# A change to a kernel

A Trainium2 kernel in Tile. Each change is traced through the code before it is run; then its result is given, and at the end why.

## The inputs

From the reference program:

~~~python
D_MODEL = 1024
BATCH = 1
SEQ = 1024
DEPTH = 1
GRID_W = 64
D_MIX = 2 * D_MODEL
SSM_HEADS = 16
SSM_HEAD_DIM = 64
D_SSM = SSM_HEADS * SSM_HEAD_DIM
SSM_GROUPS = 2
HEADS_PER_GROUP = SSM_HEADS // SSM_GROUPS
D_STATE = 128
D_CONV = 5
CHUNK = 128
CONV_DIM = D_SSM + 2 * SSM_GROUPS * D_STATE
NA_HEADS = 16
NA_HEAD_DIM = 64
D_NA = NA_HEADS * NA_HEAD_DIM
NA_MAX_ROWS = 8
NA_COLS = 16
D_FF = 4 * D_MODEL
PROJ_DIM = D_SSM + CONV_DIM + 2 * SSM_HEADS + 3 * D_NA
EPS = 1e-5
kernel_name = "hymba_ssd_natten_sqrelu_block"
_drawn_inputs = setup_inputs
def setup_inputs(seed: int = 0) -> dict:
    key = jax.random.key(seed)
    ks = jax.random.split(key, 20)
    f32 = jnp.float32
    L = DEPTH
    nrm = lambda k, shape, s: jax.random.normal(k, shape, f32) * s
    dt0 = jnp.exp(jax.random.uniform(ks[4], (L, 2, SSM_HEADS), f32, np.log(1e-3), np.log(1e-1)))
    dt_bias = dt0 + jnp.log(-jnp.expm1(-dt0))
    a_log = jnp.log(jax.random.uniform(ks[5], (L, 2, SSM_HEADS), f32, 1.0, 16.0))
    return {
        "x": jax.random.normal(ks[0], (BATCH, SEQ, D_MODEL), f32),
        "norm_mix_w": 1.0 + nrm(ks[1], (L, D_MODEL), 0.02),
        "w_in": nrm(ks[2], (L, D_MODEL, PROJ_DIM), D_MODEL ** -0.5),
        "conv_w": nrm(ks[3], (L, D_CONV, CONV_DIM), D_CONV ** -0.5),
        "conv_b": nrm(ks[6], (L, CONV_DIM), 0.02),
        "dt_bias_fwd": dt_bias[:, 0],
        "dt_bias_bwd": dt_bias[:, 1],
        "a_log_fwd": a_log[:, 0],
        "a_log_bwd": a_log[:, 1],
        "d_skip": 1.0 + nrm(ks[7], (L, SSM_HEADS), 0.02),
        "ssm_norm_w": 1.0 + nrm(ks[8], (L, D_SSM), 0.02),
        "q_norm_w": 1.0 + nrm(ks[9], (L, NA_HEAD_DIM), 0.02),
        "k_norm_w": 1.0 + nrm(ks[10], (L, NA_HEAD_DIM), 0.02),
        "rel_pos_bias": nrm(ks[11], (L, NA_HEADS, 2 * NA_MAX_ROWS - 1, 2 * NA_COLS - 1), 0.1),
        "w_out": nrm(ks[12], (L, D_MIX, D_MODEL), D_MIX ** -0.5),
        "norm_mlp_w": 1.0 + nrm(ks[13], (L, D_MODEL), 0.02),
        "w_mlp_in": nrm(ks[14], (L, D_MODEL, D_FF), D_MODEL ** -0.5),
        "w_mlp_out": nrm(ks[15], (L, D_FF, D_MODEL), D_FF ** -0.5),
    }
def setup_inputs(seed=0):
    import zlib
    import numpy as np
    out = dict(_drawn_inputs(seed))
    spreads = {}
    factors = {'norm_mix_w': 2.885,
     'conv_b': 2.881,
     'd_skip': 8.0,
     'ssm_norm_w': 5.012,
     'q_norm_w': 8.0,
     'k_norm_w': 8.0,
     'rel_pos_bias': 6.867,
     'norm_mlp_w': 3.349}
    for name, (base, spread) in spreads.items():
        noise = np.random.default_rng([zlib.crc32(name.encode()), seed]).standard_normal(out[name].shape)
        drawn = base * np.exp(spread * noise) if base else spread * noise
        out[name] = __import__('jax').numpy.asarray(drawn.astype(out[name].dtype))
    for name, factor in factors.items():
        out[name] = (out[name] * factor).astype(out[name].dtype)
    return out
~~~

## The kernel

This version passes the check below. Parts that the changes do not touch are left out, as marked.

~~~python
from contextlib import ExitStack, contextmanager, nullcontext
from functools import partial
import numpy as np
import concourse.bass as bass
import concourse.tile as tile
from concourse import mybir
from concourse._compat import with_exitstack
F32 = mybir.dt.float32
F32R = mybir.dt.float32r
BF16 = mybir.dt.bfloat16
I32 = mybir.dt.int32
AF = mybir.ActivationFunctionType
# ... lines 13 to 15 left out
P = 128
T = 1024
D = 1024
NT = T // P
KD = D // P
# ... lines 21 to 62 left out
        self.reads, self.writes, self.size, self.name = reads, writes, size, name
        self.due, self.after, self.behind, self.new, self.since = due, [], [], [], since
        self.late = late
        self.start = self.end = None
class Plan:
    MARGIN = {"PE": 0.9, "ACT": 0.25, "DVE": 0.25, "POOL": 0.25, "SP": 0.25}
# ... lines 69 to 80 left out
    def task(self, eng, cost, emit, reads=(), writes=(), due=None, size=0, name="", since=-1e3, late=0.0):
        t = Task(eng, cost, emit, list(reads), list(writes), due, size, name, since, late)
        for b in t.reads + t.writes:
            root = b.root
            if isinstance(root.made, Task) and root.made is not t:
                t.behind.append(root.made)
            if root.made is None:
                root.made = t
                if root.tag:
                    t.new.append(root)
                    self.asked[root.tag].append(root)
            for u in root.users if b is root else b.users + root.whole:
                if u is not t and u not in t.after:
                    if b in t.writes or any(w.meets(b) for w in u.writes):
                        t.after.append(u)
            for users in (root.users, root.whole if b is root else b.users):
                if t not in users:
                    users.append(t)
        self.tasks.append(t)
        return t
    def begin(self, moved, **free):
        self.moved, self.free, self.lanes = moved, free, [-1e3] * 8
    def follow(self, other):
        zero = other.free["PE"]
# ... lines 105 to 107 left out
    def order(self):
# ... lines 109 to 118 left out
        while todo:
            best = None
            for t in todo:
                at = self.ready(t, free, lanes)
                if at is None:
                    continue
# ... lines 125 to 148 left out
        at = max(free[e], t.since, lanes[0] if t.size else -1e3)
# ... lines 150 to 216 left out
):
    nc = tc.nc
    mul, add, sub = ALU.mult, ALU.add, ALU.subtract
    cp = ctx.enter_context(tc.tile_pool(name="cp", bufs=1))
    wp = ctx.enter_context(tc.tile_pool(name="wp", bufs=1))
    ps = ctx.enter_context(tc.tile_pool(name="ps", bufs=1, space=PSUM))
    dr = ctx.enter_context(tc.tile_pool(name="dr", bufs=1, space=DRAM))
    phase = {}
    def enter_phase(ph, i, mm, extra):
# ... lines 226 to 228 left out
        phase["mm"] = mm
        phase["v"] = 4 - mm
# ... lines 231 to 238 left out
    def ps_mm(name="mm"):
        return phase["ps"].tile([P, 512], F32, tag="mm", name=name, bufs=phase["mm"])
    def ps_tp(name="tp"):
        return ps.tile([P, 512], F32, tag="tp", name=name, bufs=2)
    def ps_s(name="s"):
        return ps.tile([P, 512], F32, tag="s", name=name, bufs=2)
    def ps_v(name="v"):
        return phase["ps"].tile([P, 512], F32, tag="v", name=name, bufs=phase["v"])
# ... lines 247 to 274 left out
    def split_raw(raw, lo_eng, n=1024):
        pool = phase["w"][phase["n"] % len(phase["w"])]
        phase["n"] += 1
        hi, lo = (
# ... lines 279 to 281 left out
        split_to((hi[:, 0:n], lo[:, 0:n]), raw[:, 0:n], lo_eng)
        return hi, lo
    def load_w(view, lo_eng, n=1024):
        return split_raw(load_raw(view, n), lo_eng, n)
    def load_w_nat(src, r0, nk, c0, lo_eng):
        tiles = []
        for k2 in range(nk // 2):
            v = src[r0 + 256 * k2 : r0 + 256 * (k2 + 1), c0 : c0 + 512]
            tiles.append(load_w(v.rearrange("(a p) f -> p a f", p=P), lo_eng))
        def get(k):
            hi, lo = tiles[k // 2]
            s = slice((k % 2) * 512, (k % 2) * 512 + 512)
            return hi[:, s], lo[:, s]
        return get
    def load_w_col(src, c0, n, lo_eng):
        v = src[:, c0 : c0 + n]
        hi, lo = load_w(v.rearrange("(k p) f -> p k f", p=P), lo_eng, KD * n)
        def get(k):
            s = slice(k * n, (k + 1) * n)
            return hi[:, s], lo[:, s]
        return get
    def mm3(pt, ah, al, bh, bl, first, last):
        nc.tensor.matmul(pt, lhsT=ah, rhs=bh, start=first, stop=False)
        nc.tensor.matmul(pt, lhsT=ah, rhs=bl, start=False, stop=False)
        return nc.tensor.matmul(pt, lhsT=al, rhs=bh, start=False, stop=last)
# ... lines 307 to 309 left out
    def split_from_psum(hi, lo, src, scalar=None):
        if scalar is None:
            top = nc.scalar.activation(hi, src, AF.Copy)
            nc.vector.tensor_tensor(lo, src, hi.bitcast(F32), op=sub)
        else:
            top = nc.scalar.activation(hi, src, AF.Copy, scale=scalar)
            nc.vector.scalar_tensor_tensor(
                lo, src, scalar, hi.bitcast(F32), op0=mul, op1=sub
# ... lines 318 to 324 left out
    def inv_rms(pool, ss, n, width, tag):
        r = pool.tile([P, width], F32, tag=tag, name=tag, bufs=2)
        nc.gpsimd.tensor_scalar(r, ss, 1.0 / n, EPS, op0=mul, op1=add)
        nc.gpsimd.tensor_tensor(r, r, half[:, 0:width], op=ALU.pow)
        return r
    def load_task(plan, size, out, src, reads=(), writes=(), **more):
# ... lines 331 to 340 left out
    def pair_loads(plan, p, after=()):
        Buf, part, task = plan.buf, plan.part, plan.task
# ... lines 343 to 367 left out
        if p < 2:
            kls[p] = Buf(f"kl{i}"), []
            for j in range(2):
                half_, whole = part(kls[p][0]), kls[p][0]
                kls[p][1].append(half_)
                task("POOL", 1.0, partial(lambda j, b: nc.gpsimd.memset(b.t[HD * (1 - j) : HD * (2 - j), j].bitcast(F32), 0.0), j, whole), writes=[half_], name="kl0", **free)
        kl, klp = kls[i]
        for j in range(2):
            hp = slice(HD * j, HD * j + HD)
# ... lines 377 to 388 left out
        Buf, part = plan.buf, plan.part
# ... lines 390 to 393 left out
    def y_half(plan, f, h, yh, yl, done=(), due=None):
        Buf, part, task = plan.buf, plan.part, plan.task
        load_task(
            plan,
            256,
            lambda: yl.t.bitcast(F32),
            lambda: y_dr[f, :, 4 * h : 4 * h + 4].rearrange("p c e -> p (c e)"),
            reads=done,
            writes=[yl],
            name="yl",
        )
        pt, col = Buf("tp"), pcol[:, 72 + f : 73 + f]
        def turn():
            for j in range(4):
                s = slice(j * P, (j + 1) * P)
                nc.tensor.transpose(pt.t[:, s], yl.t.bitcast(F32)[:, s], ident)
        def low():
            nc.vector.scalar_tensor_tensor(yl.t, pt.t, col, yh.t.bitcast(F32), op0=mul, op1=sub)
        task("PE", 0.44, turn, reads=[yl], writes=[pt], due=due, name="pty")
        task("ACT", 0.69, lambda: nc.scalar.activation(yh.t, pt.t, AF.Copy, scale=col), reads=[pt], writes=[yh], name="yh")
        task("DVE", 0.76, low, reads=[pt, yh], writes=[yl], due=None if due is None else due + 6, name="yl")
    def out_weights(plan, part_, h, k2, due=None):
        Buf, task = plan.buf, plan.task
        raw, w = Buf("raw"), Buf("w")
        r0 = 512 * part_ + 256 * k2
        def load():
            raw.t = wp.tile([P, 1024], F32, tag="wraw", name="wraw", bufs=2)
            nc.sync.dma_start(
                raw.t.rearrange("p (a f) -> p a f", a=2),
                w_out[0][r0 : r0 + 256, 512 * h : 512 * h + 512].rearrange("(a p) f -> p a f", p=P),
            )
        def high():
            w.t = [wp.tile([P, 1024], F32R, tag=t, name=t, bufs=3) for t in ("wh", "wl")]
            nc.scalar.activation(w.t[0], raw.t, AF.Copy)
        def low():
            nc.gpsimd.tensor_tensor(w.t[1], raw.t, w.t[0].bitcast(F32), op=sub)
        task("SP", 0.45, load, writes=[raw], size=512, name="raw")
        task("ACT", 1.06, high, reads=[raw], writes=[w], name="wh")
        task("POOL", 2.42, low, reads=[raw], writes=[w], due=due, name="wl")
        return w
# ... lines 434 to 436 left out
    with ExitStack() as ph:
# ... lines 438 to 456 left out
        with ExitStack() as p0:
# ... lines 458 to 469 left out
            for h in range(2):
                ts = range(4 * h, 4 * h + 4)
                for g in range(2):
                    s = slice(g * 512, (g + 1) * 512)
# ... lines 474 to 485 left out
                for k in range(KD):
                    pt = (ps_tp, ps_s)[k % 2]("ptn")
                    for j, t in enumerate(ts):
# ... lines 489 to 491 left out
                    d = (slice(None), k, slice(h * 512, (h + 1) * 512))
# ... lines 493 to 498 left out
                s = slice(4 * h, 4 * h + 4)
                nc.gpsimd.tensor_scalar(rcol[:, s], ssq[:, s], 1.0 / D, EPS, op0=mul, op1=add)
# ... lines 501 to 529 left out
        def proj_col(get, m, h, pt):
            for k in range(KD):
                wh, wl = get(k)
                s = (slice(None), k, slice(h * 512, (h + 1) * 512))
                mm3(pt[0:m, :], wh, wl, hTh[s], hTl[s], k == 0, k == KD - 1)
# ... lines 535 to 538 left out
        with ExitStack() as px:
            qp = px.enter_context(tc.tile_pool(name="qp", bufs=2, side="right", reuse_waits="tile"))
            def decays():
# ... lines 542 to 551 left out
                for h in range(2):
                    pt = ps_mm("pdt")
                    s = slice(h * 512, (h + 1) * 512)
                    for k in range(KD):
                        for i, ht in enumerate((hTh, hTl)):
# ... lines 557 to 565 left out
                    nc.vector.tensor_tensor(g, g, from_blocks(pt[32:64, :]), op=add)
# ... lines 567 to 586 left out
                nc.vector.tensor_tensor(
# ... lines 588 to 590 left out
                    op=add,
# ... lines 592 to 599 left out
                nc.vector.tensor_scalar(tt, u, 2.0, None, op0=add)
# ... lines 601 to 606 left out
                for n in (15, 13, 11, 9, 7, 5, 3):
                    nc.vector.scalar_tensor_tensor(pl, pl, 1.0 / n, t2, op0=add, op1=mul)
                nc.vector.scalar_tensor_tensor(pl, pl, 1.0, tt, op0=add, op1=mul)
                nc.vector.tensor_scalar(xr, xr, 0.0, None, op0=ALU.max)
                nc.vector.scalar_tensor_tensor(dt, pl, 2.0, xr, op0=mul, op1=add)
# ... lines 612 to 655 left out
            def conv(ft, ub):
# ... lines 657 to 666 left out
                for k in range(1, 5):
                    nc.vector.scalar_tensor_tensor(
                        acc, ub[:, k : k + T], tap(k), acc, op0=mul, op1=add
# ... lines 670 to 675 left out
                for g in range(2):
# ... lines 677 to 687 left out
                    else:
                        s = (slice(None), slice(4 * g, 4 * g + 4), ft - 8)
# ... lines 690 to 706 left out
        plan = Plan(
            {"mm": 3, "tp": 2, "s": 2, "v": 1, "w": 4, "raw": 4, "hl": 2, "qn": 2, "sq": 2, "rq": 2}
            | {t[0]: t[1] for t in SCAN_TILES + LENT_TILES}
            | {"rb": 2}
            | {"q0": 1, "k0": 1, "kl0": 1, "v0": 1}
# ... lines 712 to 714 left out
        make = {
            "mm": lambda: ps_mm("pq"),
            "tp": lambda: ps_tp("ptq"),
# ... lines 718 to 730 left out
        Buf, part, task = plan.buf, plan.part, plan.task
# ... lines 732 to 745 left out
        W = {}
# ... lines 747 to 749 left out
        def weights(j):
            for k in range(4):
# ... lines 752 to 767 left out
                task("DVE", 1.7, partial(low, nc.vector), reads=[raw], writes=[w], name="wl")
# ... lines 769 to 771 left out
        Z = {(g, b): Buf(None) for g in range(2) for b in range(NT)}
        def piece(j, b):
            k = 8 * j + b
            pt, rt = Buf("mm"), rcol[:, b : b + 1]
            s = slice(b * P, (b + 1) * P)
            for i in range(KD):
                def products(i=i):
                    hi, lo = W[j, i // 2].t
                    w = slice((i % 2) * 512, (i % 2) * 512 + 512)
                    mm3(pt.t, hTh[:, i, s], hTl[:, i, s], hi[:, w], lo[:, w], i == 0, i == KD - 1)
                task("PE", 0.682, products, reads=[W[j, i // 2]], writes=[pt], due=when(k) + i * 0.69, name="piece")
            if j < 2:
                zs = Buf("sz")
                task("ACT", 0.69, lambda: nc.scalar.activation(zs.t, pt.t, AF.Silu, scale=rt), reads=[pt], writes=[zs], name="silu")
                task("AQ", 0.5, lambda: nc.scalar.dma_start(szb[:, b, :, j * 512 : j * 512 + 512], zs.t), reads=[zs], writes=[Z[j, b]], size=256, due=when(k + 3), name="zst")
                return
            g, hl = (j - 2) // 3, Buf("rb" if j == 7 else "hl")
            if kind(j) == "v":
# ... lines 790 to 792 left out
                task("ACT", 0.69, lambda: nc.scalar.activation(halves()[0], h8(pt.t), AF.Copy, scale=rt), reads=[pt], writes=[hl], name="hi")
                task("DVE", 0.75, lambda: nc.vector.scalar_tensor_tensor(halves()[1], h8(pt.t), rt, halves()[0].bitcast(F32), op0=mul, op1=sub), reads=[pt], writes=[hl], name="lo")
                task("AQ", 0.4, lambda: nc.scalar.dma_start(v_dr[b, :, 8 * g : 8 * g + 8], halves_all(hl)), reads=[hl], writes=put_away(j), size=700, due=when(k + 4), name="hlst")
                return
            qn, sq, rq, tp = Buf("qn"), Buf("sq"), Buf("rq"), Buf("tp")
# ... lines 798 to 800 left out
            task("DVE", 0.68, lambda: nc.vector.tensor_reduce(sq.t, h8(qn.t), axis=mybir.AxisListType.X, op=add), reads=[qn], writes=[sq], name="sq")
            task("POOL", 2.15, lambda: inv_rms_to(rq.t, sq.t, HD), reads=[sq], writes=[rq], name="rq")
            task("DVE", 0.76, lambda: nc.vector.scalar_tensor_tensor(h8(qn.t), h8(pt.t), rt, hb(rq.t), op0=mul, op1=mul), reads=[pt, rq], writes=[qn], name="scale")
            def turn():
                for i in range(4):
                    nc.tensor.transpose(tp.t[:, i * P : (i + 1) * P], qn.t[:, i * P : (i + 1) * P], ident)
            task("PE", 0.44, turn, reads=[qn], writes=[tp], due=when(k + 3), name="turn")
            hi, lo = (lambda: hl.t[:, 0:512]), (lambda: hl.t[:, 512:1024])
            task("ACT", 0.69, lambda: nc.scalar.activation(hi(), tp.t, AF.Copy, scale=col), reads=[tp], writes=[hl], name="hi")
            task("DVE", 0.75, lambda: nc.vector.scalar_tensor_tensor(lo(), tp.t, col, hi().bitcast(F32), op0=mul, op1=sub), reads=[tp], writes=[hl], name="lo")
# ... lines 811 to 829 left out
        def inv_rms_to(r, ss, n):
            nc.gpsimd.tensor_scalar(r, ss, 1.0 / n, EPS, op0=mul, op1=add)
            nc.gpsimd.tensor_tensor(r, r, half[:, 0 : r.shape[1]], op=ALU.pow)
        SEG = {(n, q): Buf(None) for n in range(16) for q in range(2)}
        def exponents(n, q, tag, due):
# ... lines 835 to 851 left out
            for d in range(2):
# ... lines 853 to 859 left out
                task("POOL", 1.06, subtract, reads=[rb], writes=[rb] if d else [seg], name="sub")
            task(
                "DVE",
# ... lines 863 to 876 left out
        def weigh(d, c, g, xs):
            w, xh, xl = Buf("xw"), Buf("xh"), Buf("xl")
            hs = slice(8 * g, 8 * g + 8)
            task("POOL", 1.06, lambda: nc.gpsimd.tensor_tensor(h8(w.t), h8(xs.t), hb(wd[:, d, c, hs]), op=mul), reads=[xs], writes=[w], name="weigh")
            task("ACT", 0.63, lambda: nc.scalar.activation(xh.t, w.t, AF.Copy), reads=[w], writes=[xh], name="xh")
            task("DVE", 0.85, lambda: nc.vector.tensor_tensor(xl.t, w.t, xh.t.bitcast(F32), op=sub), reads=[w, xh], writes=[xl], name="xl")
# ... lines 883 to 887 left out
        def back_state(c, g, last, at):
            xh, xl = weigh(1, c, g, x_load(c, g))
            pS, new = Buf("s"), Buf("yo")
            task("PE", 0.69, lambda: mm3(pS.t, bNh[:, c, g, :], bNl[:, c, g, :], xh.t, xl.t, True, True), reads=[xh, xl, BH, BL], writes=[pS], due=at, name="pS")
            if last is None:
                task("DVE", 0.69, lambda: nc.vector.tensor_copy(new.t, pS.t), reads=[pS], writes=[new], name="stcp")
            else:
                dec = ed[:, 1, c, 8 * g : 8 * g + 8]
                task("POOL", 1.06, lambda: nc.gpsimd.tensor_tensor(h8(new.t), h8(last.t), hb(dec), op=mul), reads=[last], writes=[new], name="stdec")
                task("DVE", 0.7, lambda: nc.vector.tensor_tensor(new.t, new.t, pS.t, op=add), reads=[pS], writes=[new], name="stadd")
# ... lines 898 to 902 left out
        def step(n, direct, at):
            c, g = steps[n]
            hs, cs = slice(8 * g, 8 * g + 8), slice(c * P, (c + 1) * P)
# ... lines 906 to 919 left out
            if c or inner:
                task("ACT", 0.38, lambda: nc.scalar.activation(ch.t, src, AF.Copy), reads=[CT], writes=[ch], name="ch")
                task("DVE", 0.3, lambda: nc.vector.tensor_tensor(cl.t, src, ch.t.bitcast(F32), op=sub), reads=[ch, CT], writes=[cl], name="cl")
            pcb = Buf("tp")
            task("PE", 0.13, lambda: nc.tensor.matmul(pcb.t[:, 0:P], lhsT=bT[:, g, cs], rhs=src, start=True, stop=True), reads=[BT, CT], writes=[pcb], due=at, name="pcb")
            m, y = Buf("m"), Buf("y")
            task("DVE", 0.36, lambda: nc.vector.scalar_tensor_tensor(pcb.t[:, P : 2 * P], pcb.t[:, 0:P], 1.0, ident, op0=mul, op1=mul, accum_out=m.t[:, 8:9]), reads=[pcb], writes=[m], name="cd")
            task("DVE", 0.23, lambda: nc.vector.scalar_tensor_tensor(m.t[:, 0:8], dt[:, 1, c, hs], m.t[:, 8:9], dsk[:, hs], op0=mul, op1=add), writes=[m], name="cf")
            for seg in gm:
                task(
                    "DVE",
# ... lines 931 to 944 left out
            if inner:
# ... lines 946 to 949 left out
                task("DVE", 0.75, lambda: nc.vector.tensor_tensor(bl.t, sb.t, bh.t.bitcast(F32), op=sub), reads=[sb, bh], writes=[bl], name="bl")
                task("PE", 0.69, lambda: mm3(pS.t, bNh[:, c, g, :], bNl[:, c, g, :], xh.t, xl.t, True, True), reads=[xh, xl, BH, BL], writes=[pS], due=at, name="pS")
            task("POOL", 1.06, lambda: nc.gpsimd.tensor_tensor(h8(y.t), h8(xs.t), hb(m.t[:, 0:8]), op=mul), reads=[xs, m], writes=[y], name="y")
            def carried(d, hi, lo, due):
                py, yo = Buf("s"), Buf("yo")
                e = e1[:, d, c, hs]
                task("PE", 0.69, lambda: mm3(py.t, ch.t, cl.t, hi.t, lo.t, True, True), reads=[ch, cl, hi, lo], writes=[py], due=due, name="py")
                task("DVE", 0.69, lambda: nc.vector.tensor_tensor(h8(yo.t), h8(py.t), hb(e), op=mul), reads=[py], writes=[yo], name="yo")
                task("POOL", 1.06, lambda: nc.gpsimd.tensor_tensor(y.t, y.t, yo.t, op=add), reads=[yo], writes=[y], name="yadd")
# ... lines 959 to 962 left out
            if inner:
                if c:
                    dec = ed[:, 0, c, hs]
                    task("POOL", 1.06, lambda: nc.gpsimd.tensor_tensor(h8(st[g].t), h8(st[g].t), hb(dec), op=mul), writes=[st[g]], name="stdec")
                    task("DVE", 0.7, lambda: nc.vector.tensor_tensor(st[g].t, st[g].t, pS.t, op=add), reads=[pS], writes=[st[g]], name="stadd")
                else:
                    st[g] = Buf("st")
                    task("DVE", 0.69, lambda: nc.vector.tensor_copy(st[g].t, pS.t), reads=[pS], writes=[st[g]], name="stcp")
                sh, sl = Buf("sh"), Buf("sl")
                task("ACT", 0.64, lambda: nc.scalar.activation(sh.t, st[g].t, AF.Copy), reads=[st[g]], writes=[sh], name="sh")
                task("DVE", 0.8, lambda: nc.vector.tensor_tensor(sl.t, st[g].t, sh.t.bitcast(F32), op=sub), reads=[st[g], sh], writes=[sl], name="sl")
# ... lines 974 to 984 left out
            task("PE", 0.95, within, reads=[*gm, xs], writes=[pd], due=at + 9, name="pd")
            sz = Buf("sz")
            task("SP", 0.45, lambda: nc.sync.dma_start(sz.t, sz_dr[c, :, g * 512 : (g + 1) * 512]), reads=[Z[g, b] for b in range(NT)], writes=[sz], size=256, name="sz")
            task("DVE", 0.69, lambda: nc.vector.tensor_tensor(y.t, y.t, pd.t, op=add), reads=[pd], writes=[y], name="ypd")
            task("DVE", 0.85, lambda: nc.vector.tensor_tensor(y.t, y.t, sz.t, op=mul), reads=[sz], writes=[y], name="ysz")
            task("ACT", 0.8, lambda: nc.scalar.activation(sz.t, y.t, AF.Square, accum_out=m.t[:, 9:10]), reads=[y], writes=[sz, m], name="norm")
            task("POOL", 0.8, lambda: inv_rms_to(m.t[:, 10:11], m.t[:, 9:10], 512), writes=[m], name="ry")
            task("ACT", 0.65, lambda: nc.scalar.activation(y.t, y.t, AF.Copy, scale=m.t[:, 10:11]), reads=[m], writes=[y], name="put")
            task("AQ", 0.42, lambda: nc.scalar.dma_start(y_dr[4 * g : 4 * g + 4, :, c, :].rearrange("f p e -> p f e"), y.t.rearrange("p (f e) -> p f e", f=4)), reads=[y], writes=[YD[c, g]], size=360, due=at + 30, name="yst")
        def tables():
            zt, zero = Buf("y"), [Buf(None), Buf(None)]
            diag = [Buf(None) for _ in range(8)]
            task("POOL", 0.3, lambda: nc.gpsimd.memset(zt.t[:, 0:192], 0.0), writes=[zt], due=200, name="zt")
# ... lines 998 to 1005 left out
        last = {}
# ... lines 1007 to 1011 left out
        for m, (c, g) in enumerate(back):
            last[g] = back_state(c, g, last.get(g), when(6.0 + m))
        for m, (n, q) in enumerate(stored):
# ... lines 1015 to 1020 left out
        for i, key in enumerate((k, h, w) for h in range(2) for k in range(4) for w in range(2)):
            tag, n = lent[i]
            YT[key] = Buf(tag)
            YT[key].maker = partial(yp.tile, [P, 512], F32R, tag=tag, name=("yh", "yl")[key[2]], bufs=n)
# ... lines 1025 to 1027 left out
        first_w = [out_weights(plan, 0, 0, k2, when(65.0)) for k2 in range(2)]
# ... lines 1029 to 1054 left out
        plan.begin(14.0, PE=0.0, ACT=13.0, DVE=13.0, POOL=8.0, SP=14.0)
# ... lines 1056 to 1058 left out
    def chain(pt, ah, al, bh, bl, first, last):
        for a, b, f, l in ((ah, bh, first, False), (ah, bl, False, False), (al, bh, False, last)):
# ... lines 1061 to 1073 left out
    x2p = x2s.enter_context(tc.tile_pool(name="x2p", bufs=1, reuse_waits="tile"))
    x2 = x2p.tile([P, NT, D], F32, name="x2")
    with ExitStack() as ph:
# ... lines 1077 to 1083 left out
        before = plan
        plan = Plan(
            {"mm": 2, "tp": 2, "s": 2, "v": 2, "w": 3, "raw": 2}
# ... lines 1087 to 1090 left out
        Buf, part, task = plan.buf, plan.part, plan.task
        make = {
            "mm": lambda: ps_mm("po"),
            "tp": lambda: ps_tp("ptp"),
# ... lines 1095 to 1111 left out
        for i, b_ in enumerate((b0, b1)):
# ... lines 1113 to 1116 left out
        YH, YL = ({(k, h): Buf(None) for k in range(4) for h in range(2)} for _ in range(2))
# ... lines 1118 to 1120 left out
        X2 = [[Buf(None) for _ in range(2)] for _ in range(NT)]
        NA = [Buf(None) for _ in range(8)]
        def halves_of(yh, yl, src, lo):
            task("ACT", 1.06, lambda: nc.scalar.activation(yh(), src(), AF.Copy), **lo[0])
            e, cost = (nc.gpsimd, 2.42) if lo[1] == "POOL" else (nc.vector, 1.23)
            task(lo[1], cost, lambda: e.tensor_tensor(yl(), src(), yh().bitcast(F32), op=sub), **lo[2])
        pace = 6.8
        def w_out_part(n):
            for h in range(2):
                for k in range(4):
                    f, yh, yl = 4 * n + k, YH[k, h], YL[k, h]
                    if n == 1:
                        y_half(plan, f, h, yh, yl)
                    elif n == 2:
                        src = na_dr[f - 8, :, 512 * h : 512 * h + 512]
                        sp(256, partial(lambda yl: yl.t.bitcast(F32), yl), partial(lambda src: src, src), reads=[NA[f - 8]], writes=[yl], name="na")
                        task("ACT", 0.63, partial(lambda yh, yl: nc.scalar.activation(yh.t, yl.t.bitcast(F32), AF.Copy), yh, yl), reads=[yl], writes=[yh], name="yh")
                        task("POOL", 1.31, partial(lambda yh, yl: nc.gpsimd.tensor_tensor(yl.t, yl.t.bitcast(F32), yh.t.bitcast(F32), op=sub), yh, yl), reads=[yh], writes=[yl], name="yl")
            for h in range(2):
                ws = first_w if n == h == 0 else [out_weights(plan, n, h, k2) for k2 in range(2)]
                for t in range(NT):
                    pt, d = Buf("mm"), X2[t][h]
                    at = pace * (16 * n + 8 * h + t) + 6
                    for k in range(4):
                        def products(k=k, pt=pt, ws=ws, t=t):
                            yh, yl = YH[k, t // 4], YL[k, t // 4]
                            hi, lo = ws[k // 2].t
                            w, s = slice((k % 2) * 512, (k % 2) * 512 + 512), slice(t % 4 * P, (t % 4 + 1) * P)
                            mm3(pt.t, yh.t[:, s], yl.t[:, s], hi[:, w], lo[:, w], k == 0, k == 3)
                        task("PE", 0.682, products, reads=[YH[k, t // 4], YL[k, t // 4], ws[k // 2]], writes=[pt], due=at + 0.7 * k, name="po")
                    view = x2[:, t, h * 512 : (h + 1) * 512]
                    if n == 0:
                        sp(256, partial(lambda v: v, view), partial(lambda t, h: x[0, t * P : (t + 1) * P, h * 512 : (h + 1) * 512], t, h), writes=[d], name="x", since=0.5)
                    task("DVE", 0.69, partial(lambda v, pt: nc.vector.tensor_tensor(v, v, pt.t, op=add), view, pt), reads=[pt], writes=[d], due=at + 12, name="x2")
        def bias_for(h):
# ... lines 1156 to 1158 left out
            for o, a, b in ((0, 0, 3), (3, 1, 3), (5, 0, 2)):
                def masked(s=slice(o * P, (o + b - a) * P), a=a, b=b):
                    nc.gpsimd.tensor_tensor(
# ... lines 1162 to 1164 left out
                        op=add,
                    )
                task("POOL", 0.35 * (b - a), masked, reads=[raw, nam], writes=[mb], name="mb")
# ... lines 1168 to 1173 left out
        def attend(H, mb, loaded, yT, yparts, den, dens):
            q, qp, k, kp, kl, klp, v = loaded
            hh = H % 2
            hp = slice(HD * hh, HD * hh + HD)
# ... lines 1178 to 1180 left out
            def weigh(g):
                for i in range(2):
                    c0, c1 = max(spans[g][0], 4 * i), min(spans[g][1], 4 * i + 4)
                    if c0 >= c1:
                        continue
                    first, last_ = g == 3 * i, g == 4 + 3 * i
                    def products(i=i, c0=c0, c1=c1, first=first, last_=last_):
                        for r in (pths, ptls):
                            nc.tensor.matmul(
                                pv[i].t[:, (c0 - 4 * i) * P : (c1 - 4 * i) * P],
                                lhsT=v.t[:, g, hh],
                                rhs=r.t[:, g, c0 - g + 1 : c1 - g + 1, :],
                                start=first and r is pths,
                                stop=last_ and r is ptls,
                                skip_group_check=True,
                            )
                    task(
                        "PE",
                        2 * ((c1 - c0) * 0.0533 + 0.014),
                        products,
# ... lines 1201 to 1205 left out
                    if last_:
                        yo = partial(lambda i: to_grid(yT.t[hp], i), i)
                        task("ACT", 0.59, partial(lambda yo, i: nc.scalar.copy(yo(), from_blocks(pv[i].t[0:HD])), yo, i), reads=[pv[i]], writes=[yparts[hh, i]], name="yo")
                        task("DVE", 0.7, partial(lambda yo, i: nc.vector.tensor_tensor(yo(), yo(), from_blocks(pv[i].t[HD:P]), op=add), yo, i), reads=[pv[i]], writes=[yparts[hh, i]], due=due(g) + 14, name="yo")
            for b in range(NT):
# ... lines 1211 to 1214 left out
                pt, pr, pp, mx = Buf("s"), Buf("pr"), Buf("tp"), part(nmx)
                def scores(b=b, n=n, g0=g0, g1=g1, pt=pt):
                    qs, ks = slice(b * P, (b + 1) * P), slice(g0 * P, g1 * P)
                    nc.tensor.matmul(pt.t[:, 0:n], lhsT=q.t[:, hh, qs], rhs=k.t[:, hh, ks], start=True, stop=False)
                    nc.tensor.matmul(pt.t[:, 0:n], lhsT=q.t[:, hh, qs], rhs=kl.t[:, hh, ks], start=False, stop=True)
                def shift(b=b, n=n, o=o, pt=pt, pr=pr):
                    nc.vector.tensor_tensor_reduce(
# ... lines 1222 to 1226 left out
                        op0=add,
# ... lines 1228 to 1239 left out
                def turn(m=m, pr=pr, pp=pp):
                    for j in range(m):
                        s = slice(j * P, (j + 1) * P)
                        nc.tensor.transpose(pp.t[:, s], pr.t[:, s], ident)
                def split(which, b=b, n=n, g0=g0, m=m, pp=pp):
                    s0 = 2 * g0 + b + 1
                    hi, *lo = (
# ... lines 1247 to 1250 left out
                    if which:
                        nc.vector.tensor_tensor(lo[0], pv3, hi.bitcast(F32), op=sub)
                    else:
                        nc.scalar.activation(hi, pv3, AF.Copy)
                cells = [[t[g, b] for g in range(g0, g1)] for t in PT]
                task("PE", 2 * (n / 2400 + 0.014), scores, reads=[qp[hh, 0], qp[hh, 1], *kp, klp[hh]], writes=[pt], due=due(b), name="psc")
                task("DVE", 0.18 * m + 0.1, shift, reads=[pt, mb], writes=[pr, mx], name="ttr")
                task("ACT", 0.11 * m + 0.39, weights_, reads=[mx], writes=[pr, dens[hh, b]], name="exp")
                task("PE", 0.11 * m, turn, reads=[pr], writes=[pp], due=due(b) + 3.5, name="ptp")
                task("ACT", 0.1 * m + 0.19, partial(split, 0), reads=[pp], writes=cells[0], name="hi")
                task("DVE", 0.135 * m + 0.15, partial(split, 1), reads=[pp, *cells[0]], writes=cells[1], name="lo")
# ... lines 1262 to 1267 left out
        def divide(p, yT, yparts, den, at):
            dv = lambda: den.t.rearrange("p h b -> p (h b)")
            pt, rd, rb, dr_ = Buf("tp"), Buf("rd"), Buf("rb"), Buf(None)
            rbp = [part(rb) for _ in range(2)]
            task("DVE", 0.25, lambda: nc.vector.reciprocal(dv(), dv()), writes=[den], name="recip")
            task("PE", 0.12, lambda: nc.tensor.transpose(pt.t[0:16, 0:P], dv(), ident), reads=[den], writes=[pt], name="ptd")
# ... lines 1274 to 1282 left out
                    name="rb",
                )
            for h in range(2):
                def scale_(h=h):
                    yo = to_grid(yT.t, h)
                    nc.gpsimd.tensor_tensor(yo, yo, from_blocks(rb.t[:, h * 512 : (h + 1) * 512]), op=mul)
                task("POOL", 1.31, scale_, reads=rbp, writes=[yparts[0, h], yparts[1, h]], name="divide")
            if p < 7:
                sp(512, lambda: na_dr[p], lambda: yT.t, reads=[yT], writes=[NA[p]], name="nast", due=at + 24)
            else:
                hl = Buf("kl0")
                hi, lo = part(hl), part(hl)
                tail.append(hl)
                task("ACT", 1.06, lambda: nc.scalar.activation(hl.t[:, 0], yT.t, AF.Copy), reads=[yT], writes=[hi], name="hi")
                task("DVE", 1.23, lambda: nc.vector.tensor_tensor(hl.t[:, 1], yT.t, hl.t[:, 0].bitcast(F32), op=sub), reads=[yT, hi], writes=[lo], name="lo", due=at + 16)
            if p == 6:
                for j, tag in enumerate(("q0", "k0", "v0")):
                    hl = Buf(tag)
                    hi, lo = part(hl), part(hl)
                    view = partial(lambda hl, tag, n: (hl.t.rearrange("p b h e -> p (b h e)").rearrange("p (n t) -> p n t", n=2) if tag == "v0" else hl.t)[:, n], hl, tag)
                    sp(512, partial(lambda view: view(1).bitcast(F32), view), partial(lambda j: na_dr[4 + j], j), reads=[NA[4 + j]], writes=[lo], name="na")
                    task("ACT", 1.06, partial(lambda view: nc.scalar.activation(view(0), view(1).bitcast(F32), AF.Copy), view), reads=[lo], writes=[hi], name="hi")
                    task("POOL", 2.42, partial(lambda view: nc.gpsimd.tensor_tensor(view(1), view(1).bitcast(F32), view(0).bitcast(F32), op=sub), view), reads=[hi], writes=[lo], name="lo", due=at + 34)
                    tail.append((hl, tag))
        for n in range(2):
            w_out_part(n)
        for p in range(8):
            loaded = pair_loads(plan, p) if p else handed_on(plan, first_pair)
            yT, den = Buf("yT"), Buf("den")
            yparts = {(hh, i): part(yT) for hh in range(2) for i in range(2)}
            dens = {(hh, b): part(den) for hh in range(2) for b in range(NT)}
            for hh in range(2):
                at = attend(2 * p + hh, bias_for(2 * p + hh), loaded, yT, yparts, den, dens)
# ... lines 1316 to 1322 stand in the diff
            t = b.t.rearrange("p b h e -> p (b h e)").rearrange("p (n t) -> p n t", n=2) if tag == "v0" else b.t
            return t[:, 0], t[:, 1]
        last = [pair_of(b, tag) for b, tag in tail[:3]] + [(tail[3].t[:, 0], tail[3].t[:, 1])]
        pa.close()
    wq, hA = (
        b0s.enter_context(tc.tile_pool(name=n, bufs=1, side="right", reuse_waits="tile"))
        for n in ("wq", "hA")
    )
    hc = {}
    def hc_tile(i, n):
        if i in (5, 6):
            tag = {(6, 0): "q", (6, 1): "k", (5, 0): "v", (5, 1): "kl"}[i, n]
            return b0.tile([P, 4, 512], F32R, tag=tag, name=f"h{i}", bufs=1)
        return hA.tile([P, 4, 512], F32R, tag=f"h{i}{n}", name=f"h{i}")
    raws, hls = [wp] * 2 + [wq] * 6, [wp] * 3
    def raw_tile():
        return ring_tile("raw", raws, ("wraw",), (F32,))[0]
    def w_split(src, eng):
        hl = ring_tile("hl", hls, ("wh", "wl"), (F32R, F32R))
        split_to(hl, src, eng)
        return hl
    with ExitStack() as ph:
        phase["ps"] = ph.enter_context(
            tc.tile_pool(name="ps3", bufs=1, space=PSUM, reuse_waits="tile")
        )
        phase["mm"] = 4
        hq = None
        class Block:
            def __init__(self, fb):
                self.fb = fb
                self.a, self.w = {}, {}
                if fb > 1:
                    self.load("11")
                    self.X = [ps_mm("px1") for _ in range(2)]
            def load(self, *names):
                for n in names:
                    if n in self.a:
                        continue
# ... lines 1361 to 1369 left out
            def split(self, i, hl=None):
# ... lines 1371 to 1373 left out
                if i == 6:
                    a["s1"], a["s2"] = raw_tile(), raw_tile()
                    nc.vector.tensor_tensor(a["s1"], a["21"], a["22"], op=add)
# ... lines 1377 to 1386 left out
            def product(self, i):
                if i == 2:
                    self.Y = [ps_tp("py1") for _ in range(2)]
                elif i == 5:
                    self.Y = [ps_s("pz1") for _ in range(2)]
                self.to = self.X if i in (1, 6, 7, 4) else self.Y
                wh, wl = self.w[i]
                hh, hl = hc[i]
                for j in range(2):
                    for k in range(4):
                        s = slice(k * 256 + j * P, k * 256 + j * P + P)
# ... lines 1398 to 1412 left out
            def sums(self, i):
                c11, c12, c21, c22 = (self.c[n] for n in (1, 2, 3, 4))
                for j, pt in enumerate(self.to):
# ... lines 1416 to 1419 left out
                    else:
                        c = {2: c11, 7: c22, 3: c12}[i][:, j]
                        nc.vector.tensor_tensor(c, c, pt, op=add)
# ... lines 1423 to 1433 left out
                elif i == 3:
                    nc.vector.tensor_tensor(s1, c12, c22, op=add)
# ... lines 1436 to 1447 left out
        before = plan
        plan = Plan(
            {"mm": 4, "tp": 2, "s": 2, "w": 3, "raw": 2, "wq": 6, "jk": 1, "ss": 2, "r0": 2}
            | {f"h{i}{n}": 1 for i in (1, 2, 3, 4, 7) for n in range(2)}
            | {t: 1 for t in ("q0", "k0", "v0", "kl0")}
        )
        Buf, part, task = plan.buf, plan.part, plan.task
        load = partial(load_task, plan)
        make = {
            "mm": lambda: ps_mm("po"),
            "tp": lambda: ps_tp("ptn"),
            "s": lambda: ps_s("ptn"),
            "raw": lambda: wp.tile([P, 1024], F32, tag="wraw", name="wraw", bufs=2),
            "wq": lambda: wq.tile([P, 1024], F32, tag="wraw", name="wraw", bufs=6),
# ... lines 1462 to 1466 left out
        Y3 = [plan.given(Buf(tag)) for tag in ("q0", "k0", "v0", "kl0")]
        w0 = [plan.given(Buf("w"), b.t) for b in get0_w]
        X2 = [[Buf(None) for _ in range(2)] for _ in range(NT)]
        WB = Buf(None)
        H = {}
        for i in (1, 2, 3, 6, 5, 7, 4):
            for n in range(2):
                tag = {(6, 0): "q0", (6, 1): "k0", (5, 0): "v0", (5, 1): "kl0"}.get((i, n), f"h{i}{n}")
# ... lines 1475 to 1478 left out
        def split_task(src, w, lo, due=None):
            task("ACT", 1.06, lambda: nc.scalar.activation(w.t[0], src.t, AF.Copy), reads=[src], writes=[w], name="wh")
            eng, cost = (nc.gpsimd, 2.42) if lo == "POOL" else (nc.vector, 1.23)
            task(lo, cost, lambda: eng.tensor_tensor(w.t[1], src.t, w.t[0].bitcast(F32), op=sub), reads=[src], writes=[w], due=due, name="wl")
            return w
        def side_tile(k2):
            t = hA.tile([P, 2, 1024], F32R, tag=f"h7{k2}", name="wside")
            return t[:, 0], t[:, 1]
        w1 = []
        for k2 in range(2):
            raw, w = Buf("raw"), Buf(f"h7{k2}")
            w.maker = partial(side_tile, k2)
            r0 = 1536 + 256 * k2
# ... lines 1492 to 1498 left out
            w1.append(split_task(raw, w, ("POOL", "DVE")[k2]))
        def block_load(kb, n):
            kh, fh = int(n[1]) - 1, int(n[0]) - 1
            raw, c0 = Buf("wq"), kb.fb * 512 + fh * 256
            def emit():
                kb.a[n] = raw.t
                nc.sync.dma_start(
                    raw.t.rearrange("p (k f) -> p k f", k=4),
                    w_mlp_in[0][kh * 512 : (kh + 1) * 512, c0 : c0 + 256].rearrange("(k p) f -> p k f", p=P),
                )
            task("SP", 0.45, emit, writes=[raw], size=512, name="mlpw")
            return raw
        def block_product(kb, i, raw, tag, due):
            w = split_task(raw, Buf("w"), "POOL")
            to = [Buf(tag) for _ in range(2)]
            for j, pt in enumerate(to):
                pt.maker = partial((ps_mm, ps_tp)[tag == "tp"], "px1" if tag == "mm" else "py1")
                for k in range(4):
                    def products(pt=pt, k=k, j=j):
                        (wh, wl), s = w.t, slice(k * 256 + j * P, k * 256 + j * P + P)
                        chain(pt.t, wh[:, s], wl[:, s], H[i, 0].t[:, k], H[i, 1].t[:, k], k == 0, k == 3)
                    task("PE", 0.682, products, reads=[w, H[i, 0], H[i, 1]], writes=[pt], due=due + 2.75 * j + 0.69 * k, name=f"k{kb.fb}{i}")
            return w, to
        def turned(src, x, i, t, tag, due):
            pt = Buf(tag)
            s = (slice(None), slice(None), slice(t * P, t * P + P))
            def turn():
                for j in range(4):
                    nc.tensor.transpose(pt.t[:, j * P : (j + 1) * P], src[:, j * P : (j + 1) * P], ident)
            view = lambda: pt.t.rearrange("p (j t) -> p j t", j=4)
            task("PE", 0.44, turn, reads=[x], writes=[pt], due=due, name="ptn")
            task("ACT", 0.69, lambda: nc.scalar.activation(H[i, 0].t[s], view(), AF.Copy), reads=[pt], writes=[HP[i, 0, t]], name="hi")
            task("DVE", 0.73, lambda: nc.vector.tensor_tensor(H[i, 1].t[s], view(), H[i, 0].t[s].bitcast(F32), op=sub), reads=[pt, HP[i, 0, t]], writes=[HP[i, 1, t]], name="lo")
        halves_ = (slice(0, 512), slice(512, 1024))
        def difference(eng, o, p, q):
            (to, ho), (tp_, hp), (tq, hq_) = o, p, q
# ... lines 1535 to 1553 stand in the diff
            def root(ss=ss, r0=r0):
                nc.gpsimd.tensor_scalar(r0.t, ss.t, 1.0 / D, EPS, op0=mul, op1=add)
                nc.gpsimd.tensor_tensor(r0.t, r0.t, half[:, 0:1], op=ALU.pow)
# ... lines 1557 to 1581 stand in the diff
        k0.X, k0.Y, k1.X = ([b.t for b in bs] for bs in (X, Y, Z))
        for i in (1, 2, 3, 6, 5, 7, 4):
            hc[i] = [H[i, n].t for n in range(2)]
        nps.close()
        x2s.close()
        hq = ph.enter_context(tc.tile_pool(name="hq", bufs=1, reuse_waits="tile"))
        for fb in range(8):
            kb = (k0, k1)[fb] if fb < 2 else Block(fb)
            kb.load("12", "21", "22")
            kb.tiles()
            for i in ORD:
                if i not in kb.w:
                    kb.split(i)
                if not (i == 1 and fb < 2 or i == 2 and fb == 0):
                    kb.product(i)
                elif i == 1:
                    kb.to = kb.X
                else:
                    kb.to = kb.Y
                kb.sums(i)
    b0s.close()
    with ExitStack() as ph:
        phase["ps"] = ph.enter_context(
            tc.tile_pool(name="ps4", bufs=1, space=PSUM, reuse_waits="tile")
        )
        rb, wy, x0, ra, a2, a1, ar_ = (
            ph.enter_context(tc.tile_pool(name=n, bufs=1, side="right", reuse_waits="tile"))
            for n in ("rb", "wy", "x0", "ra", "a2", "a1", "ar")
        )
        x1, a3 = (
            ph.enter_context(tc.tile_pool(name=n, bufs=1, reuse_waits="tile")) for n in ("x1", "a3")
        )
# ... lines 1614 to 1636 left out
        for fb in range(4):
# ... lines 1638 to 1658 left out
            X = [ps_mm("px2") for _ in range(4)]
            Y = [ps_tp("py2"), ps_tp("py2"), ps_s("py2"), ps_s("py2")]
            for i in ORD:
# ... lines 1662 to 1679 left out
                if i == 5:
                    Y = [ps_tp("pz2"), ps_tp("pz2"), ps_s("pz2"), ps_s("pz2")]
                for t in range(4):
                    pt = (X if i in (1, 6, 7, 4) else Y)[t]
                    ts = slice(t * P, t * P + P)
                    for u in range(2):
                        (ah, al), (wh, wl) = wa[u]
                        for a in range(2):
                            s = slice(a * 512 + t * P, a * 512 + t * P + P)
                            d = slice(a * 512, a * 512 + 512)
# ... lines 1690 to 1696 left out
                    nc.vector.tensor_tensor(d, d, pt, op=add)
# ... lines 1698 to 1740 left out
~~~

## The check

Each version is built for the chip and then run in the instruction-level simulator with its race detector on. The run must end, and the outputs must be finite and agree with the reference within bounds. A version can fail by a data race, a semaphore race, a deadlock, NaN or inf, wrong values, a read of memory that it has not written, or a refusal by the build. The simulator fills memory that was never written with NaN and refuses most reads of bytes that still belong to an earlier tile. Tile gives a tile its slot at its first write; tiles of one tag take their slots in the order in which the code first writes them, while other ready work may be reordered; a deadlock over slots is found when the kernel is built.

## Change 1, to the kernel above

~~~diff
--- before.py
+++ after.py
@@ -1316,7 +1316,7 @@
             divide(p, yT, yparts, den, at)
             if p == 3:
                 w_out_part(2)
-        get0_w = [out_weights(plan, 3, 0, k2) for k2 in range(2)]
+        get0_w = [out_weights(plan, 3, 0, k2, 280.0 + k2) for k2 in range(2)]
         plan.follow(before)
         run(plan, make)
         def pair_of(b, tag):
@@ -1535,19 +1535,21 @@
             e, cost = (nc.gpsimd, 1.2) if eng == "POOL" else (nc.vector, 0.8)
             a, b, c = (x2[:, t, halves_[h]] for t, h in (o, p, q))
             task(eng, cost, lambda: e.tensor_tensor(a, b, c, op=sub), reads=[X2[tp_][hp], X2[tq][hq_]], writes=[X2[to][ho]], name="diff")
-        for t in range(NT):
+        groups = [(0, 0), (4, 0), (1, 0), (0, 1), (4, 1), (1, 1), (5, 0), (5, 1)]
+        groups += [(2, 0), (2, 1), (6, 0), (6, 1), (3, 0), (7, 0), (3, 1), (7, 1)]
+        for m, (t, h) in enumerate(groups):
+            pt, d, at = Buf("mm"), x2[:, t, halves_[h]], 3.2 * m
+            for k in range(4):
+                def products(pt=pt, k=k, h=h, t=t):
+                    yh, yl = last[k]
+                    hi, lo = (w0, w1)[h][k // 2].t
+                    f, s = slice((k % 2) * 512, (k % 2) * 512 + 512), slice(t * P, (t + 1) * P)
+                    mm3(pt.t, yh[:, s], yl[:, s], hi[:, f], lo[:, f], k == 0, k == 3)
+                task("PE", 0.682, products, reads=[Y3[k], (w0, w1)[h][k // 2]], writes=[pt], due=at + 0.7 * k, name="po")
+            task("DVE", 0.69, partial(lambda d, pt: nc.vector.tensor_tensor(d, d, pt.t, op=add), d, pt), reads=[pt], writes=[X2[t][h]], due=at + 4.5, name="x2")
+            if not h:
+                continue
             xt = x2[:, t, :]
-            for h in range(2):
-                pt, d = Buf("mm"), x2[:, t, halves_[h]]
-                at = 2.85 * (2 * t + h)
-                for k in range(4):
-                    def products(pt=pt, k=k, h=h, t=t):
-                        yh, yl = last[k]
-                        hi, lo = (w0, w1)[h][k // 2].t
-                        f, s = slice((k % 2) * 512, (k % 2) * 512 + 512), slice(t * P, (t + 1) * P)
-                        mm3(pt.t, yh[:, s], yl[:, s], hi[:, f], lo[:, f], k == 0, k == 3)
-                    task("PE", 0.682, products, reads=[Y3[k], (w0, w1)[h][k // 2]], writes=[pt], due=at + 0.7 * k, name="po")
-                task("DVE", 0.69, partial(lambda d, pt: nc.vector.tensor_tensor(d, d, pt.t, op=add), d, pt), reads=[pt], writes=[X2[t][h]], due=at + 4.5, name="x2")
             load(512, partial(lambda t: x2_dr[t], t), partial(lambda xt: xt, xt), reads=X2[t], due=at + 12, name="x2st")
             jk, ss, r0 = Buf("jk"), Buf("ss"), Buf("r0")
             task("ACT", 1.3, partial(lambda xt, jk, ss: nc.scalar.activation(jk.t, xt, AF.Square, accum_out=ss.t), xt, jk, ss), reads=X2[t], writes=[jk, ss], name="sq")
@@ -1557,25 +1559,25 @@
             task("POOL", 0.8, root, reads=[ss], writes=[r0], name="r0")
             task("DVE", 1.4, partial(lambda xt, r0: nc.vector.scalar_tensor_tensor(xt, xt, r0.t, wb, op0=mul, op1=mul), xt, r0), reads=[r0, WB], writes=X2[t], name="norm")
             if t < 4:
-                turned(x2[:, t, 0:512], X2[t][0], 1, t, "tp", at + 11)
-                turned(x2[:, t, 512:1024], X2[t][1], 2, t, "s", at + 12)
+                turned(x2[:, t, 0:512], X2[t][0], 1, t, "tp", at + 13)
+                turned(x2[:, t, 512:1024], X2[t][1], 2, t, "s", at + 14)
                 continue
             u = t - 4
-            turned(x2[:, t, 512:1024], X2[t][1], 3, u, "tp", at + 11)
+            turned(x2[:, t, 512:1024], X2[t][1], 3, u, "tp", at + 13)
             difference("DVE", (u, 0), (t, 0), (u, 0))
-            difference("POOL", (t, 0), (t, 1), (t, 0))
+            difference("POOL" if u < 3 else "DVE", (t, 0), (t, 1), (t, 0))
             difference("DVE", (t, 1), (t, 1), (u, 0))
-            difference("POOL", (u, 1), (u, 1), (t, 1))
-            turned(x2[:, t, 512:1024], X2[t][1], 6, u, "s", at + 16)
-            turned(x2[:, u, 0:512], X2[u][0], 5, u, "s", at + 17)
-            turned(x2[:, t, 0:512], X2[t][0], 7, u, "s", at + 18)
-            turned(x2[:, u, 512:1024], X2[u][1], 4, u, "s", at + 19)
+            difference("POOL" if u < 3 else "DVE", (u, 1), (u, 1), (t, 1))
+            turned(x2[:, u, 0:512], X2[u][0], 5, u, "s", at + 16)
+            turned(x2[:, t, 0:512], X2[t][0], 7, u, "tp" if u < 3 else "s", at + 17)
+            turned(x2[:, t, 512:1024], X2[t][1], 6, u, "s", at + 18)
+            turned(x2[:, u, 512:1024], X2[u][1], 4, u, "tp" if u < 3 else "s", at + 19)
         k0, k1 = Block(0), Block(1)
         raw0 = {n: block_load(k0, n) for n in ("11", "12")}
-        wk1, X = block_product(k0, 1, raw0["11"], "mm", 46.0)
-        wk2, Y = block_product(k0, 2, raw0["12"], "tp", 66.0)
+        wk1, X = block_product(k0, 1, raw0["11"], "mm", 52.0)
+        wk2, Y = block_product(k0, 2, raw0["12"], "tp", 58.0)
         raw0 |= {n: block_load(k0, n) for n in ("21", "22")}
-        wk3, Z = block_product(k1, 1, block_load(k1, "11"), "mm", 52.0)
+        wk3, Z = block_product(k1, 1, block_load(k1, "11"), "mm", 64.0)
         plan.follow(before)
         run(plan, make)
         k0.w, k1.w = {1: wk1.t, 2: wk2.t}, {1: wk3.t}
~~~

### Trace

1. The diff, in order.
 - Hunk 1: the two `get0_w` calls gain `due` 280 and 281. In `out_weights` this reaches only the POOL task `wl` (tags `raw`, `w`).
 - Hunk 2: the nest over `t`, then `h`, becomes one walk over 16 `groups`. It touches `mm` banks, `X2[t][h]`, `Y3`, `w0`, `w1`. Pacing changes from 2.85 to 3.2, and the per-token tail runs only at `h == 1`.
 - Hunk 3: `turned` dues shift. Two differences go to DVE at `u == 3`. Transposes 6, 5, 7, 4 are registered as 5, 7, 6, 4, and 7 and 4 use tag `tp` while `u < 3`. `block_product` dues become 52, 58, 64.

2. Hunk 1. Can `low` run before `w.t` exists? `high` has `writes=[w]` and `low` has `writes=[w]`. In `task`, `if b in t.writes` makes `low` follow `high`, whatever the due. The `raw` slot has three users (load, high, low), all registered. The number of tiles is the same, and `plan.given(Buf("w"), b.t) for b in get0_w` still reads a filled `w.t`, because `run(plan, make)` comes first. No memory, shape or count changes. How `order` weighs a due is left out, but due is not part of `after`.

3. Hunk 2, coverage. The list gives t=0,4,1 with h=0; t=0,4,1 with h=1; (5,0),(5,1); (2,0),(2,1),(6,0),(6,1); (3,0),(7,0),(3,1),(7,1). That is 16 distinct pairs, each of 8 tokens twice, with h=0 ahead of h=1 every time. No half of x2 misses its final sum or takes it twice.

4. Are the token's two adds registered before its store and norm? At m=3 (0,1), X2[0][0] was written at m=0 and X2[0][1] just above. At m=7 (5,1), m=6 wrote the other half. At m=15 (7,1), m=13 did. The store has `reads=X2[t]` and the norm has `writes=X2[t]`, so the norm follows the store and x2_dr receives the unnormalised sum, as intended.

5. Does token t>=4 find token u normalised? The t=4 tail is at m=4 and the u=0 tail at m=3. t=5 is at m=7, u=1 at m=5. t=6 is at m=11, u=2 at m=9. t=7 is at m=15, u=3 at m=14. Each u is first, and its transposes 1 and 2 read X2[u] before the differences write it. `difference` writes X2[to][ho], a user conflict with those reads, so the order is kept.

6. Late binding: does any closure see a later loop value? `products` binds pt, k, h, t. The add uses `partial` with d and pt, the square and norm use `partial`, and `root` binds ss and r0. `last`, `w0` and `w1` are fixed. `xt` is assigned after the `continue` but before its uses, and passed by partial. In `turned` and `difference` the values are parameters or locals of each call.

7. Algebra of hunk 3. The differences are (u,0)=(t,0)-(u,0), (t,0)=(t,1)-(t,0), (t,1)=(t,1)-(u,0), (u,1)=(u,1)-(t,1), in that registered order. Transposes 6, 5, 7, 4 read (t,1), (u,0), (t,0), (u,1), all after the last difference, so permuting them leaves every source the same. The diff also keeps each H index with its source. DVE in place of POOL at u=3 operates on fp32 SBUF views through the same `tensor_tensor` call, and `e` follows `eng`. The operands lie in one tile with all 128 partitions, hence one start quadrant.

8. PSUM tags. `turned` gives `tp` or `s`. `make` has both, 2 bufs each, and each tile is one [P,512] bank. Four 128-column fp32 transposes fill a bank without accumulation. Copy `hi` and subtraction `lo` both list `reads=[pt]`, so a slot has its real readers registered.

9. Suspicion: is there a slot cycle? H[6,0], H[6,1], H[5,0], H[5,1] carry tags `q0`, `k0`, `v0`, `kl0`, one buffer each, held by Y3 until all 16 groups have multiplied. H[7,n] shares `h7n` with `w1`. The t=4 tail is at m=4, so u=0 transposes 5 and 6 may fill both `s` banks, and 7 a `tp` bank, while eleven groups remain. A later request for `s` then queues behind them. Do the remaining products need any of those banks? They read Y3 and w0/w1 and write `mm` (4 bufs). An `mm` bank is released by the DVE add, which reads only that bank and writes X2[t][h] for a half not yet touched by any tail. The chain closes without `tp` or `s`: products through m=15 can finish, Y3 and w1 release, and the `hi` and `lo` copies drain the banks.

10. Could a strict due order on PE still lock it? Token 1's transpose 2 is due at 16+14=30, ahead of m=15's products at 48 to 50.1. The loop printed in `order` skips a task when `at is None`, so an unready one does not stop the loop from picking another. The old constants agree: transpose 7 of u=0 was due at 2.85*9+18=43.65 and waited for an `s` bank whose release needed Y3 free, at 42.75+2.1=44.85. That passing code had the same inversion. The emitted order puts a tile's first write after the previous holder's users, so Tile sees no backward wait.

11. Block products. X and Z ask four `mm` banks after all 16 groups. Y asks both `tp` banks after every `turned` `tp`, including the new ones, since `block_product` is registered later. Y's banks stay live into `Block`, where `kb.sums(2)` reads them; `turned` no longer wants them. `w` remains 3: w0 two, wk1 one, wk2 and wk3 after w0. `wq` has 5 loads for 6 slots. Products read `H[i, 0]` as a whole, and `task` includes the users of the root, so all parts HP precede them. Changed dues for Y and Z leave the request order in each tag alone.

12. Small rings: `jk` 1, `ss` 2 and `r0` 2 are requested per tail in registered order (0,4,1,5,2,6,3,7), and each chain needs only its own token. No circular hold appears. HP indices stay 0..3.

13. Weighing. The riskiest new access is the early t=4 set of transposes holding `s` and `tp` banks for H tiles that wait on Y3 and w1. It is closed by the products needing only `mm`, and by the `at is None` skip. The remaining doubt is in the left-out lines of `order` and `ready`. No data order, closure, index or space fault was found, so the forecast is a pass.

Verdict before the run: it passes the check (chance of passing: 88 in 100).

### Result

The version deadlocked.

~~~text
DeadlockException: Deadlock detected!
Tile wraw_9467 (needed by I-9468, InstDMACopy from kernel.py::1364) is waiting for a slot of tag 'wraw' (without tag= or offset=, a tile's tag is its name) of pool 'wq' (bufs=6); all of that tag's slots are held by wraw_8656, wraw_8658, wraw_8660, wraw_8662, wraw_9463, wraw_9465.
Tile wh_9325 (needed by I-9327, InstActivation from kernel.py::308) is waiting for a slot of tag 'wh' (without tag= or offset=, a tile's tag is its name) of pool 'wp' (bufs=3); all of that tag's slots are held by wh_9000, wh_9014, wh_9295.
Tile wraw_9689 (needed by I-9690, InstDMACopy from kernel.py::1364) is waiting for a slot of tag 'wraw' (without tag= or offset=, a tile's tag is its name) of pool 'wp' (bufs=2); all of that tag's slots are held by wraw_9290, wraw_9687.
Tile ptn_9223 (needed by I-9224, InstMatmult from kernel.py::1527) is waiting for a slot of tag 'tp' of pool 'ps' (bufs=2); all of that tag's slots are held by py1_9204, py1_9219.
If the tiles on a line above must be live at the same time, raise bufs= for their tag or give some of them another tag.
  line 1739, in kernel: with tile.TileContext(nc, schedule_with_timeline_sim=True) as tc:
~~~

## Trying a fix

The `ptn` line names the root: `ptn_9223`, a transpose in `turned`, waits while `py1_9204` and `py1_9219` hold both `tp` banks. Step 11 took registration order for request order. The change set Y's due to 58, so its second bank starts at 60.75 and 61.44, around token 7's `tp` transpose at 48+13=61; before, 66 stood against 53.75. The plan likely counts a Y bank free after its four products, yet `Block` keeps both for `kb.sums(2)`. That adds into `c11`, a tile of `hq` on the bytes of `x2`, which this transpose still has to read: a cycle. The `wraw` and `wh` lines are likely consequences. Y must follow every `tp` transpose. Reads of H[1], H[2], H[3], H[7] and H[4] guarantee this. The other `block_product` calls use `mm`, where the final groups are due first.

~~~diff
--- before.py
+++ after.py
@@ -1518,5 +1518,6 @@
                         (wh, wl), s = w.t, slice(k * 256 + j * P, k * 256 + j * P + P)
                         chain(pt.t, wh[:, s], wl[:, s], H[i, 0].t[:, k], H[i, 1].t[:, k], k == 0, k == 3)
-                    task("PE", 0.682, products, reads=[w, H[i, 0], H[i, 1]], writes=[pt], due=due + 2.75 * j + 0.69 * k, name=f"k{kb.fb}{i}")
+                    full = [H[m, n] for m in ((1, 2, 3, 7, 4) if tag == "tp" else (i,)) for n in range(2)]
+                    task("PE", 0.682, products, reads=[w, *full], writes=[pt], due=due + 2.75 * j + 0.69 * k, name=f"k{kb.fb}{i}")
             return w, to
         def turned(src, x, i, t, tag, due):
~~~

Each listed H pair is filled only after its transposes, so no `turned` can ask for `tp` once Y holds both banks. X and Z need only H[1] and `mm`, and the transposes need nothing from Y, so the added reads close no cycle. No tile or byte is added. The remaining risk is a second slot conflict hidden behind this one, perhaps from the left-out lines of `order`; a pass is likely. Chance of passing: 84 in 100.

The patched version passed the check.

The patched version passed, and no chip ran it. The run confirms that holding Y back cures the fault. It orders more than the fault needs: Y also awaits token 7's transposes 7 and 4, which use `s`. The later of the two is given the due 48+19=67, past Y's new due of 58. In the try, the second Y bank starts at 60.75 alone; 61.44 is the due of its next product. "X and Z need only H[1] and `mm`" is false: their products also read `w`. X and Z together keep all four `mm` banks past the plan, and no printed read ties them to the last group, (7, 1): only their dues, 52 and 64 against 48, put it first, so that order could be registered likewise.

## Why change 1 failed

The rule comes from the message and the check: a tile that asks for a slot when every slot of its tag has a holder whose last user depends on that tile never gets one. `kb.to = kb.Y` hands the plan's Y banks to `kb.sums(i)` at `i == 2`, so they must outlive the plan until that is done. Before the change no registered dependency kept every `tp` transpose ahead of Y; in the printed lines only the dues did, and how `order` weighs them is left out.

On a chip. The build stops while the instructions are being ordered, so no program exists and nothing reaches a chip.

The trace in hindsight. The forecast of a pass was wrong. Step 11 failed at "Y asks both `tp` banks after every `turned` `tp`, including the new ones, since `block_product` is registered later." The dues to compare stood in the diff. The same step noted that Y's banks stay live into `Block`, which is half of the cycle, then dropped it with "`turned` no longer wants them". Its last sentence, that changed dues leave the request order in each tag alone, is false for `tp`.

Step 10 said that the emitted order puts a first write after the previous holder's users. That can cover only users registered as tasks. The Y banks' later user is `kb.sums`, run after `run(plan, make)`. Step 9 tested `s` and `tp` only against the `mm` products and never against Y. The arithmetic in steps 9 and 10 recounts correctly. Step 13 ranked the t = 4 transposes as the riskiest access; the patched version leaves them as the change set them and passes.

To carry over. When a change retimes tasks that share a tag with tiles kept alive past the plan, or moves tasks to such a tag, compare the long-lived tiles' due with the latest due of every other request of that tag, check whether those tiles can hold every slot of the tag while their later users need those requests, and register that order as a dependency where dues alone carry it.
